# A change to a kernel

A Trainium2 kernel in raw Bass. Each change is traced through the code before it is run; then its result is given, and at the end why.

## The inputs

From the reference program:

~~~python
D_MODEL = 1024
BATCH = 1
SEQ = 256
DEPTH = 2
GRID_W = 64
CTX_LEN = 256
HEAD_DIM = 64
ATTN_SCALE = HEAD_DIM ** -0.5
BLOCK = 128
N_MIX_HEADS = D_MODEL // HEAD_DIM
A_HEADS = N_MIX_HEADS // 2
A_KV_HEADS = A_HEADS // 4
A_WINDOW = 128
B_HEADS = N_MIX_HEADS - A_HEADS
NA_KH_MAX = 8
NA_KW = 16
NA_QCOLS = 16
NA_KCOLS = 32
C_HEADS = D_MODEL // (2 * HEAD_DIM)
C_VDIM = 2 * HEAD_DIM
ROPE_THETA = 10000.0
ROPE_AXIS_DIM = HEAD_DIM // 2
FF_DIM = 256 * math.ceil(8 * D_MODEL / (3 * 256))
N_EXPERTS = 8
TOP_K = 2
EXPERT_FF = 7 * D_MODEL // 2
LN_EPS = 1e-5
N_EVEN = (DEPTH + 1) // 2
N_ODD = DEPTH // 2
DN_ALPHA = (2 * DEPTH) ** 0.25
DN_BETA = (8 * DEPTH) ** -0.25
MASK_VALUE = -1e30
A_Q = A_HEADS * HEAD_DIM
A_KV = A_KV_HEADS * HEAD_DIM
B_W = B_HEADS * HEAD_DIM
AB_SPLITS = [A_Q, A_Q + A_KV, A_Q + 2 * A_KV, A_Q + 2 * A_KV + B_W, A_Q + 2 * A_KV + 2 * B_W]
AB_IN = A_Q + 2 * A_KV + 3 * B_W
AB_OUT = A_Q + B_W
C_QK = C_HEADS * 2 * HEAD_DIM
~~~

The reference program's inputs, by name, type and shape:

~~~text
x: float32 [1, 256, 1024]
c: float32 [1, 1024]
ctx: float32 [1, 256, 1024]
c_ctx: float32 [1024]
w_mod: float32 [2, 1024, 6144]
b_mod: float32 [2, 6144]
ln_g: float32 [2, 2, 1024]
ln_b: float32 [2, 2, 1024]
w_in_ab: float32 [1, 1024, 2304]
w_out_ab: float32 [1, 1024, 1024]
sink_a: float32 [1, 8]
rpb_b: float32 [1, 8, 15, 31]
w_in_c: float32 [1, 1024, 3072]
w_out_c: float32 [1, 1024, 1024]
lam_c: float32 [1, 4, 64]
subln_c: float32 [1, 128]
w_ffn_up: float32 [1, 1024, 5632]
w_ffn_down: float32 [1, 2816, 1024]
w_router: float32 [1, 1024, 8]
w_exp_up: float32 [1, 8, 1024, 7168]
w_exp_down: float32 [1, 8, 3584, 1024]
~~~

## The kernel

This version passes the check below. Parts that the changes do not touch are left out, as marked.

~~~python
import math
from contextlib import ExitStack
import numpy as np
import concourse.bass as bass
from concourse import mybir
F32 = mybir.dt.float32
F32R = mybir.dt.float32r
U32 = mybir.dt.uint32
I32 = mybir.dt.int32
ALU = mybir.AluOpType
ACT = mybir.ActivationFunctionType
AX = mybir.AxisListType
P = 128
D = 1024
# ... lines 15 to 17 left out
BLK = 4
# ... lines 19 to 38 left out
SCALE = HD ** -0.5
# ... lines 40 to 47 left out
MRING = 8
# ... lines 49 to 53 left out
NS = 3
BIG = 2 * P
SLOTS = BIG + NS * LANE
# ... lines 57 to 95 left out
def item_constants():
# ... lines 97 to 111 left out
    cm[:, M_3N:M_3N + NE] = NS * n[:NE]
    cm[:, M_NI:M_NI + NI] = n
    for j in range(NS):
        cm[:, M_SLOT + j * NI:M_SLOT + (j + 1) * NI] = NS * n + j
    return cm
def trunk(nc, x, ctx_in, vecs, consts, item_consts, w_mod, ln_g, ln_b, w_in_ab, w_out_ab, sink_a, rpb, w_in_c,
          w_out_c, lam_c, subln, w_up, w_down, w_router, w_eup, w_edown, out):
    ctx = ExitStack()
    with ctx:
        base = 16512
        def sb(name, shape, dt, off):
            return nc.alloc_sbuf_tensor_at(name, shape, dt, offset=base + off)
        def sem(name):
            return ctx.enter_context(nc.semaphore(name))
        K = 1024
        X = sb("X", [P, BLK, D], F32, 0)
# ... lines 128 to 137 left out
        VT = sb("VT", [P, 160], F32, o); o += 640
        ST = sb("ST", [P, KT, LANE], F32, o); o += 1024
        MODC = sb("MODC", [P, DEPTH, 48, 2], F32, o); o += 768
        SINK = sb("SINK", [P, A_HEADS], F32, o); o += 32
        LAMP = sb("LAMP", [P, 4 * HD], F32, o); o += 1024
        SUBC = sb("SUBC", [P, 1], F32, o); o += 32
        SM = sb("SM", [P, 384], F32, o); o += 1536
# ... lines 145 to 169 left out
        GATE = sb("GATE", [P, 2, D], F32, R0 + 64 * K)
# ... lines 171 to 174 left out
        NST = EFT // 4
        up_order = [(0, "g", 0), (0, "g", 1), (1, "g", 0), ("big", "g", 0),
                    (1, "g", 1), (2, "g", 0), (2, "g", 1), ("big", "g", 1),
                    (0, "u", 0), (0, "u", 1), (1, "u", 0), ("big", "u", 0),
                    (1, "u", 1), (2, "u", 0), (2, "u", 1), ("big", "u", 1)]
        order = [(who, what, st, kh) for st in range(NST) for who, what, kh in up_order]
        order += [(who, "d", st, 0) for st in range(NST) for who in (0, 1, "big", 2)]
        order += [(who, "d", st, 1) for st in range(NST) for who in (0, "big", 1)]
        order += [(2, "d", st, 1) for st in range(NST)]
        CPI = len(order)
        BPI = 6 * NST
        SPI = CPI - BPI
        big_at = [q for q, o in enumerate(order) if o[0] == "big"]
        small_at = [q for q, o in enumerate(order) if o[0] != "big"]
        assert CPI % MRING == 0 and len(big_at) == BPI
        FS = sb("FS", [P, KT, NS * LANE], F32, 0)
# ... lines 191 to 196 left out
        BH = sb("BH", [P, 2, CW], F32R, 60 * K)
        RAWA = sb("RAWA", [P, 4, CW], F32, 76 * K)
        RAWAL = sb("RAWAL", [P, 4, CW], F32R, 76 * K)
# ... lines 200 to 205 stand in the diff
        GS = sb("GS", [P, NS, EFT, LANE], F32, R0 + 40 * K)
        o = R0 + 40 * K + 4 * NS * EFT * LANE
        MT = sb("MT", [P, 2, 512], F32, o); o += 4096
        AF = sb("AF", [P, 2, 512], F32, o); o += 4096
        TL = sb("TL", [P, 2, 4, BIG], F32R, o - 8192)
        SSIL = sb("SSIL", [P, NS, P], F32, o); o += 4 * NS * P
        assert o <= R0 + 60 * K
        CM = sb("CM", [P, CM_ALL], F32, R0 + 60 * K)
# ... lines 214 to 222 stand in the diff
        MX = lambda g: SM[:, (g % 2) * 8:(g % 2) * 8 + 8]
        MM = lambda g: SM[:, 16 + (g % 2) * 4:20 + (g % 2) * 4]
        NM = lambda g: SM[:, 24 + (g % 2) * 4:28 + (g % 2) * 4]
        SU = lambda g: SM[:, 32 + (g % 2) * 4:36 + (g % 2) * 4]
        SD = lambda g: SM[:, 40 + (g % 2) * 4:44 + (g % 2) * 4]
        SE = lambda g: SM[:, 48 + (g % 2) * 4:52 + (g % 2) * 4]
        RI = lambda g: SM[:, 56 + (g % 2) * 4:60 + (g % 2) * 4]
        LT = SM[:, 64:72]
        LAM = SM[:, 72:73]
        SS = lambda q: SM[:, 256 + 16 * q:264 + 16 * q]
        SR2 = lambda q: SM[:, 264 + 16 * q:272 + 16 * q]
        ST6 = SM[:, 96:144].rearrange("p (b s) -> p b s", b=4)
        MV = SM[:, 144:152].rearrange("p (b s) -> p b s", b=4)
        SV = SM[:, 152:156]
        SQ = SM[:, 156:160]
        RS = SM[:, 160:164]
        NMR = SM[:, 164:168]
        M8 = SM[:, 176:192].rearrange("p (b e) -> p b e", b=2)
        IF = SM[:, 192:208].rearrange("p (b e) -> p b e", b=2)
        DIF, EXD, SUD = SM[:, 208:210], SM[:, 210:212], SM[:, 212:214]
        WTOP = SM[:, 214:218].rearrange("p (b r) -> p b r", b=2)
        OH = SM[:, 288:320].rearrange("p (b r e) -> p b r e", b=2, r=2)
        OHW = SM[:, 320:352].rearrange("p (b r e) -> p b r e", b=2, r=2)
        MASKS = SR[:, 0:16].rearrange("p (b e) -> p b e", b=2)
        MASKP = SR[:, 16:144].rearrange("p (b c) -> p b c", b=2)
        POS = SR[:, 144:288].rearrange("p (b c) -> p b c", b=2)
        KEYC, RANK, PRES0, PRES, NIT, IDXC = (SR[0:NC, 288 + i:289 + i] for i in range(6))
        KEYR, CMPR = SR[0:NC, 296:304], SR[0:NC, 304:312]
# ... lines 251 to 256 stand in the diff
        def mod_row(n):
            if n < MOD_PRE:
                return ROWS_PRE[:, n % 2, :].rearrange("p (j q) -> p j q", j=4)
# ... lines 260 to 271 left out
        for nh in range(2):
# ... lines 273 to 275 left out
        for st in range(FT // 2):
# ... lines 277 to 280 left out
        for nh, u, nk, k0 in units:
# ... lines 282 to 287 left out
        for nh in range(2):
# ... lines 289 to 291 left out
        for nh in range(2):
# ... lines 293 to 424 left out
        s_bused = sem("big_chunk_used")
# ... lines 426 to 437 left out
        s_y = sem("expert_out_copied")
        s_gtp = sem("return_matrix_in_psum")
        s_gtc = sem("return_matrix_ready")
        s_sc2 = sem("scattered_in_psum")
# ... lines 442 to 447 stand in the diff
        s_lame = sem("lambda_exp_done")
        s_dve = sem("vector_chain")
# ... lines 450 to 560 left out
        def expert_raw(q):
            slot = q % MRING
            return RAWA[:, slot, :] if slot < 4 else RAWB[:, slot - 4, :]
        def expert_low(q):
            slot = q % MRING
# ... lines 566 to 580 left out
        def small_used(who, what, st, h, i):
            return s_sused, i * SPI + (SPI + small_at.index(order.index((who, what, st, h))) + 1)
# ... lines 583 to 586 left out
        def _(sp):
# ... lines 588 to 590 left out
            def load_tokens(half):
                cols = slice(half * 512, (half + 1) * 512)
                for b in range(2):
                    sp.dma_start(X[:, b, cols], ctx_in[0, b * P:(b + 1) * P, cols]).then_inc(s_x[half], 16)
                    sp.dma_start(X[:, 2 + b, cols], x[0, b * P:(b + 1) * P, cols]).then_inc(s_x[half], 16)
# ... lines 596 to 637 left out
            for n, (b, half) in enumerate(((2, 0), (2, 1), (3, 0), (3, 1))):
                cols = slice(half * 512, (half + 1) * 512)
                sp.wait_ge(s_fin, n + 1)
                sp.dma_start(out[0, (b - 2) * P:(b - 1) * P, cols], X[:, b, cols]).then_inc(s_out, 16)
# ... lines 642 to 691 left out
        def _(pe):
            mm = nc.tensor.matmul
# ... lines 694 to 700 left out
            def mod_columns(n, bank):
                pe.wait_ge(s_modrow, n + 1)
                for j in range(4):
                    at = (mod_block(n) * 4 + j) * 2
# ... lines 705 to 776 left out
            def h_halves():
                for n, b in enumerate(ln_blocks(0)):
# ... lines 779 to 784 left out
                    for dt in range(KT):
                        bank, at = half_place(1, turn, dt)
# ... lines 787 to 790 left out
            def turn_latents(n):
# ... lines 792 to 796 left out
                for dt in range(KT):
                    bank, at = half_place(2, 0, dt)
# ... lines 799 to 802 left out
            def turn_context(part):
# ... lines 804 to 808 left out
                for dt in range(4 * part, 4 * part + 4):
                    bank, at = half_place(2, 1, dt)
# ... lines 811 to 1124 left out
            def router():
                pe.wait_ge(s_wr, 16)
                for k in (0, 4, 1, 5, 2, 6, 3, 7):
# ... lines 1128 to 1132 left out
                    last = mm(PS[lane:lane + LANE, 4, 0:SEQ], WR[:, k, :], F[:, k, CTX:TOK],
# ... lines 1134 to 1137 left out
                for b in range(2):
                    last = mm(PS[:, 5, b * NE:(b + 1) * NE], LSUM[:, b * P:(b + 1) * P], CM[:, M_SUM:M_SUM + NE],
# ... lines 1140 to 1144 left out
                for b in range(2):
                    mm(PS[0:NC, 3, 8:16], one[:, 0:NC], MASKS[:, b, :], start=(b == 0), stop=(b == 1))
                pe.wait_ge(s_rm, 2)
                for b in range(2):
                    last = mm(PS[0:NC, 3, 0:1], MASKP[:, b, :], one[:, 0:1], start=(b == 0), stop=(b == 1))
                last.then_inc(s_rk, 1)
                mm(PS[:, 2, 0:8], tri, MASKS[:, 0, :], start=True, stop=True)
                mm(PS[:, 2, 8:16], tri, MASKS[:, 1, :], start=True, stop=False)
                mm(PS[:, 2, 8:16], one, MASKS[:, 0, :], start=False, stop=True).then_inc(s_rk, 1)
                pe.wait_ge(s_pr, 1)
                mm(PS[0:NC, 3, 16:24], one[0:NC, 0:NC], CMPR, start=True, stop=True).then_inc(s_nd, 1)
                pe.wait_ge(s_pp, 1)
                mm(PS[0:NC, 3, 24:25], tri[0:NC, 0:NC], PRES, start=True, stop=True).then_inc(s_ix, 1)
                pe.wait_ge(s_isel, 1)
                n = (NS + 1) * NI
                mm(PS[0:1, 3, 32:32 + n], CM[0:NC, M_C:M_C + 1], CHOICE, start=True, stop=True)
                mm(PS[0:1, 3, 72:72 + n], CM[0:NC, M_E:M_E + 1], CHOICE, start=True, stop=True).then_inc(s_tb, 1)
            def gather_small(dt):
                for b in range(2):
                    last = mm(PS[:, 7 if dt < 4 else 6, dt % 4 * NS * LANE:(dt % 4 + 1) * NS * LANE],
                              X[:, 2 + b, dt * P:(dt + 1) * P], SEL[:, b, BIG:SLOTS], start=(b == 0), stop=(b == 1))
                if dt % 4 == 3:
                    last.then_inc(s_gsm, 1)
            def gather_big(dt):
                for b in range(2):
                    last = mm(PS[:, dt // 2, dt % 2 * BIG:(dt % 2 + 1) * BIG], X[:, 2 + b, dt * P:(dt + 1) * P],
# ... lines 1171 to 1173 left out
            def gather(i, dt):
                if dt >= 2:
                    pe.wait_ge(s_gev, i * KT + (dt - 1))
                for b in range(2):
                    last = mm(PS[:, 7 if dt % 2 == 0 else 1, 0:SLOTS], X[:, 2 + b, dt * P:(dt + 1) * P],
                              SEL[:, b, 0:SLOTS], start=(b == 0), stop=(b == 1))
                last.then_inc(s_gat, 1)
            def scatter(b, bank):
                for n in range(2 + NS):
# ... lines 1183 to 1195 stand in the diff
                pe.wait_ge(s_ln, ln_before[3])
                pe.wait_ge(s_gate, 12)
                for dt in range(KT):
# ... lines 1199 to 1202 left out
                def phases(i):
                    first = isinstance(i, int)
                    def big_up(st, what, kh):
# ... lines 1206 to 1210 left out
                        pe.wait_ge(s_blo, i * BPI + (BPI + a + 1))
# ... lines 1212 to 1218 left out
                        last.then_inc(s_bused, 1)
                    def small_up(st, j, what, kh):
                        n = 6 * st + 3 * (what == "u") + j
                        q = order.index((j, what, st, kh))
                        if kh == 0:
                            if n >= 2:
                                pe.wait_ge(s_sev, i * (6 * NST) + (n - 1))
                            elif not first:
                                pe.wait_ge(s_y, i * 10 + (6 + j))
                        pe.wait_ge(*expert_landed(q, i))
                        w = kview("m", expert_raw(q))
                        for k in range(4):
                            last = mm(PS[k * LANE:(k + 1) * LANE, 4 + n % 2, :],
# ... lines 1232 to 1234 left out
                    def small_turn(n):
# ... lines 1236 to 1238 left out
                        if n % 2 == 1:
                            if n == 7:
                                pe.wait_ge(s_bga, i * (2 * NST) + 2)
                            elif n in (9, 11, 15):
                                pe.wait_ge(s_gtc, i * 3 + {9: 1, 11: 2, 15: 3}[n])
# ... lines 1244 to 1247 left out
                        for ht in range(4):
                            last = nc.tensor.transpose(PS[:, turn_bank(n), ht * P:(ht + 1) * P],
                                                       SST[:, n % 3, ht * P:(ht + 1) * P], ident)
# ... lines 1251 to 1269 left out
                    def big_down(nh, st):
# ... lines 1271 to 1275 left out
                        pe.wait_ge(s_blo, i * BPI + (BPI + a + 1))
                        wh, wl = kview("m", BH[:, a % 2, :]), kview("m", expert_low(big_at[a]))
                        for k in range(4):
                            for s in range(2):
                                sl = slice(s * P, (s + 1) * P)
# ... lines 1281 to 1287 stand in the diff
                            if st == 0 and j < 2:
                                pe.wait_ge(s_sev, i * (6 * NST) + (6 * NST - 1 + j))
                            if st == 0 and j == 2:
# ... lines 1291 to 1296 stand in the diff
                            last = mm(PS[k * LANE:(k + 1) * LANE, 4 + j, :], GS[:, j, st * 4 + k, :], w[:, k, :],
                                      start=(st == 0), stop=(st == NST - 1))
                        last.then_inc(s_sused, 1)
                    def up():
# ... lines 1301 to 1304 left out
                        for st in range(NST):
# ... lines 1306 to 1313 left out
                            if st == 0 and not first:
                                pe.wait_ge(s_y, i * 10 + 10)
                                scatter(0, 6)
# ... lines 1317 to 1328 left out
                            if st == 0 and not first:
                                pe.wait_ge(s_sadd, i * (6 * NST) + 2)
                                scatter(1, 6)
# ... lines 1332 to 1341 left out
                                back_turn(1)
                            small_up(st, 2, "u", 1)
                            big_up(st, "u", 1)
# ... lines 1345 to 1371 stand in the diff
                                    pe.wait_ge(s_selb, i + 2)
                                    pe.wait_ge(s_myd, i * 4 + 2)
                                gather(i + 1, 2 * st)
# ... lines 1375 to 1387 stand in the diff
                phases(0)[0]()
                with pe.Fori(0, last_i) as i:
                    phases(i)[1](True)
# ... lines 1391 to 1404 left out
        def _(act):
# ... lines 1406 to 1417 left out
            def mod_row_out(n, bank):
                act.wait_ge(s_modused, 2 * n + 2)
                fn(mod_row(n), PS[:, bank, :].rearrange("p (j q) -> p j q", j=4), ACT.Copy)\
# ... lines 1421 to 1425 left out
            def modulate_first(half):
                act.wait_ge(s_xt, 4 * half + 4)
                act.wait_ge(s_modc, half + 1)
                for dt in (4 * half + 2, 4 * half + 3):
                    for s, lo in ((1, 0), (0, CTX)):
                        last = fn(F[:, dt, lo:lo + 256], F[:, dt, lo:lo + 256], ACT.Identity,
                                  bias=MODC[:, 0, dt, s:s + 1], scale=MODC[:, 0, 8 + dt, s:s + 1])
# ... lines 1433 to 1443 left out
            def h_phase(h):
                l, seg = h // 2, 3 * (h % 2)
                act.wait_ge(s_modc, 4 + MOD_ATT)
                for dt in range(KT):
                    act.wait_ge(s_hps, h_before[h] + dt + 1)
                    for s, lo in ((1, 0), (0, CTX)):
                        if h == 3 and s == 1:
                            continue
                        last = fn(F[:, dt, lo:lo + 256], PS[:, dt % 4, lo:lo + 256], ACT.Identity,
                                  bias=MODC[:, l, seg * 8 + dt, s:s + 1],
                                  scale=MODC[:, l, (seg + 1) * 8 + dt, s:s + 1])
                    last.then_inc(s_hf, 1)
            def h_router():
                act.wait_ge(s_modf, 1)
                act.wait_ge(s_hps, h_before[3] + 3)
                for dt in range(4):
                    fn(F[:, dt, CTX:TOK].rearrange("p (b q) -> p b q", b=2), PS[:, 0:2, dt * P:(dt + 1) * P],
                       ACT.Identity, bias=MODF[:, 0, dt:dt + 1], scale=MODF[:, 1, dt:dt + 1]).then_inc(s_hf, 1)
# ... lines 1462 to 1480 left out
            def attention0():
                gs = groups[0]
                def exps(gi, b, j):
# ... lines 1484 to 1486 left out
                    fn(probs0(gi)[:, j, 0:nk], probs0(gi)[:, j, 0:nk], ACT.Exp, bias=NM(gi)[:, j:j + 1],
# ... lines 1488 to 1517 left out
            def attention1():
                def exps(i):
                    gi = NG0 + i
                    for j in range(4):
                        act.wait_ge(s_nm, NG0 + 4 * i + j + 1)
                        fn(S[:, gi % 2, j, :], PS[:, S1_BANKS[j], :], ACT.Exp, bias=NM(gi)[:, j:j + 1],
                           scale=SCALE, accum_out=SU(gi)[:, j:j + 1]).then_inc(s_exp, 1)
# ... lines 1525 to 1529 left out
                def squares(i):
                    q, g = i // 4, i % 4
                    act.wait_ge(s_osb, i + 1)
                    for h in range(2):
                        at = 2 * g + h
                        fn(TQ[:, :], osb1(q)[:, at * P:(at + 1) * P], ACT.Square,
                           accum_out=SS(q)[:, at:at + 1]).then_inc(s_sqa, 1)
# ... lines 1537 to 1540 left out
                def block_hi(q):
                    b = 2 + q
                    for half in range(2):
                        act.wait_ge(s_otp, 2 * q + half + 1)
                        fn(HH[:, half * 4:half * 4 + 4, b * P:(b + 1) * P],
                           PS[:, turn1_bank(q, half), :].rearrange("p (j q) -> p j q", j=4), ACT.Copy,
                           scale=SUBC[:, :]).then_inc(s_oth, 1)
# ... lines 1548 to 1582 left out
            def modulate(h, turn, dts):
                l, seg = h // 2, 3 * (h % 2)
                half, toks = half_tokens(h, turn)
                for dt in dts:
                    act.wait_ge(s_hps, h_before[h] + turn * KT + min(dt // 2 * 2 + 2, KT))
                    bank, at = half_place(h, turn, dt)
                    fn(F[:, dt, toks], PS[:, bank, at:at + CTX], ACT.Identity,
                       bias=MODC[:, l, seg * 8 + dt, 1 - half:2 - half],
                       scale=MODC[:, l, (seg + 1) * 8 + dt, 1 - half:2 - half]).then_inc(s_hf, 1)
# ... lines 1592 to 1608 left out
            def norm_router():
                for i, b in enumerate(ln_blocks(2)):
# ... lines 1611 to 1613 left out
                    fn(X[:, b, :], X[:, b, :], ACT.Identity, bias=NMR[:, b:b + 1], scale=RS[:, b:b + 1])\
# ... lines 1615 to 1673 left out
            def gathered(i, dt):
                act.wait_ge(s_gat, i * KT + (dt + 1))
                ps = PS[:, 7 if dt % 2 == 0 else 1, 0:SLOTS]
                shift, scale = MODC[:, 1, 24 + dt, 0:1], MODC[:, 1, 32 + dt, 0:1]
                fn(FE[:, dt, :], ps[:, 0:BIG], ACT.Identity, bias=shift, scale=scale)
                fn(FS[:, dt, :], ps[:, BIG:SLOTS], ACT.Identity, bias=shift, scale=scale).then_inc(s_gev, 1)
# ... lines 1680 to 1683 left out
            def out_one(j, nh, i):
                if j == "big":
                    act.wait_ge(s_bused, i * BPI + (4 * NST + (nh + 1) * NST))
                    for s in range(2):
                        fn(YA[:, s, :], PS[:, 2 * nh + s, :], ACT.Copy).then_inc(s_y, 1)
# ... lines 1689 to 1694 stand in the diff
                last = fn(FS[:, dt, :], PS[:, 7 if dt < 4 else 6, dt % 4 * NS * LANE:(dt % 4 + 1) * NS * LANE],
                          ACT.Identity, bias=MODC[:, 1, 24 + dt, 0:1], scale=MODC[:, 1, 32 + dt, 0:1])
                if dt % 4 == 3:
# ... lines 1698 to 1700 left out
            for kh in range(2):
                for dt in (4 * kh, 4 * kh + 1):
                    act.wait_ge(s_gat, 4 * kh + 2)
                    fn(FE[:, dt, :], PS[:, dt // 2, dt % 2 * BIG:(dt % 2 + 1) * BIG], ACT.Identity,
                       bias=MODC[:, 1, 24 + dt, 0:1], scale=MODC[:, 1, 32 + dt, 0:1]).then_inc(s_gev, 2)
# ... lines 1706 to 1708 left out
            def phases(i):
                def big_hi(a):
                    act.wait_ge(*expert_landed(big_at[a], i))
                    if a >= 2 or not isinstance(i, int):
                        act.wait_ge(s_bused, i * BPI + (a - 1))
                    fn(BH[:, a % 2, :], expert_raw(big_at[a]), ACT.Copy).then_inc(s_bhi, 1)
                def big_silu(st):
                    act.wait_ge(s_bused, i * BPI + (4 * st + 2))
# ... lines 1717 to 1724 left out
                def big_product_hi(n):
                    st = n % NST
                    act.wait_ge(s_bused, i * BPI + (4 * NST + max(n - 1, 0)))
# ... lines 1728 to 1730 left out
                def small_copy(st, at):
                    n = 6 * st + at
                    act.wait_ge(*small_used(at % 3, "gu"[at // 3], st, 1, i))
                    if n >= 3:
                        act.wait_ge(s_stp, i * (6 * NST) + (n - 2))
                    fn(SST[:, n % 3, :], PS[:, 4 + n % 2, :], ACT.Copy).then_inc(s_sev, 1)
# ... lines 1737 to 1739 left out
                def back_copy(part):
                    act.wait_ge(s_gtp, i * 3 + (part + 1))
                    n = 2 if part < 2 else 1
                    fn(BACK[:, 2 * part:2 * part + n, :],
                       PS[:, 6, 0:n * 2 * P].rearrange("p (n q) -> p n q", n=n), ACT.Copy).then_inc(s_gtc, 1)
# ... lines 1745 to 1769 left out
                    big_product_hi(0)
                def down(more):
                    for nh in range(2):
# ... lines 1773 to 1782 stand in the diff
                                big_copy(NST - 1, 0)
                                big_copy(NST - 1, 1)
# ... lines 1785 to 1790 stand in the diff
                    out_one(1, 1, i)
                    out_one("big", 1, i)
                    for dt in range(KT):
# ... lines 1794 to 1796 left out
                    out_one(2, 1, i)
# ... lines 1798 to 1808 left out
        def _(dve):
# ... lines 1810 to 1814 left out
            def link(ins):
                ins.then_inc(chain_sem[0], 1)
                chain[0] += 1
                dve.wait_ge(chain_sem[0], term[0] + chain[0])
            def split(upto):
                for c in range(done[0], min(upto, C_MOE)):
                    dve.wait_ge(s_hi, c + 1)
                    n = width(c)
                    v.tensor_tensor(WL[:, c % 2, 0:n], raw("weight", c)[:, 0:n], WH[:, c % 2, 0:n].bitcast(F32),
                                    ALU.subtract).then_inc(s_lo, 1)
# ... lines 1825 to 1828 left out
            for l in range(DEPTH):
                for seg in (1, 4):
                    at = VT[:, l * 48 + seg * 8:l * 48 + seg * 8 + 8]
                    link(v.tensor_scalar(at, at, 1.0, None, ALU.add))
            mod_batches = [0]
            def mod_columns(n0, n1, bank):
# ... lines 1835 to 1838 left out
                ps = PS[:, bank, nb * 2:ne * 2].rearrange("p (n s) -> p n s", s=2)
                v.tensor_tensor(MODC[:, l, nb:ne, :], ps, VT[:, l * 48 + nb:l * 48 + ne].unsqueeze(2)
                                .to_broadcast([P, ne - nb, 2]), ALU.add).then_inc(s_modc, 1)
            def first_columns(half, bank):
# ... lines 1843 to 1845 left out
                v.tensor_tensor(pick(MODC[:, 0, 0:16, :].rearrange("p n s -> p (n s)"), 2), pick(PS[:, bank, 0:32], 2),
                                pick(VT[:, 0:16], 1).to_broadcast([P, 2, 4, 2]), ALU.add).then_inc(s_modc, 1)
            def first_split(half):
                for j in range(4):
                    dt = 4 * half + j
                    if j < 2:
                        for s, lo in ((1, 0), (0, CTX)):
                            last = v.tensor_scalar(F[:, dt, lo:lo + 256], F[:, dt, lo:lo + 256], MODC[:, 0, 8 + dt, s:s + 1],
# ... lines 1854 to 1858 left out
                    v.tensor_tensor(HL[:, dt, :], F[:, dt, :], HH[:, dt, :].bitcast(F32),
                                    ALU.subtract).then_inc(s_hr, 1)
# ... lines 1861 to 1872 left out
            prod = SM[:, 240:368].rearrange("p (a c) -> p a c", a=2)
            link(v.tensor_tensor(prod, lp[:, :, 0, :], lp[:, :, 1, :], ALU.mult))
            v.reduce_sum(LT[:, 0:2], prod, AX.X).then_inc(s_lam, 1)
# ... lines 1876 to 1882 left out
            def fold(l, seg, j):
                g, b = (VT[:, 112 + 8 * (2 * j + r):120 + 8 * (2 * j + r)].unsqueeze(2).to_broadcast([P, KT, 2])
                        for r in range(2))
                shift, scale = (MODC[:, l, 8 * (seg + r):8 * (seg + r + 1), :] for r in range(2))
                tmp = SM[:, 368:384].rearrange("p (k s) -> p k s", s=2)
                link(v.tensor_tensor(tmp, scale, b, ALU.mult))
                link(v.tensor_tensor(shift, shift, tmp, ALU.add))
                return v.tensor_tensor(scale, scale, g, ALU.mult)
            def h_split(h, turn, ks):
                    half, toks = half_tokens(h, turn)
                    for k in ks:
                        dve.wait_ge(s_hf, h_before[h] + turn * KT + k + 2)
                        link(v.tensor_copy(HH[:, k:k + 2, toks], F[:, k:k + 2, toks]))
                        v.tensor_tensor(HL[:, k:k + 2, toks], F[:, k:k + 2, toks],
                                        HH[:, k:k + 2, toks].bitcast(F32), ALU.subtract).then_inc(s_hr, 1)
# ... lines 1898 to 1914 left out
            def attention0():
# ... lines 1916 to 1918 left out
                def front(gi, b, g):
                    nk = n_keys(0, b)
                    two = b >= 2
                    for j in range(4):
# ... lines 1923 to 1927 left out
                        if two:
                            add = CN[:, C_MA + (b - 2) * SEQ:C_MA + (b - 1) * SEQ] if g < 2 else \
                                BIAS[:, b - 2, 4 * (g - 2) + j, :]
                            v.tensor_tensor_reduce(out=probs0(gi)[:, j, CTX:TOK], in0=PS[:, u % 2, CTX:TOK], in1=add,
                                                   scale=SCALE, scalar=-3e38, op0=ALU.add, op1=ALU.max,
# ... lines 1933 to 1966 left out
                def block_lo(i):
# ... lines 1968 to 1970 left out
                    v.tensor_tensor(HL[:, 2 * g:2 * g + 2, b * P:(b + 1) * P],
                                    PS[:, 4 + i % 2, 0:256].rearrange("p (j q) -> p j q", j=2),
                                    hd.bitcast(F32), ALU.subtract).then_inc(s_otr, 1)
# ... lines 1974 to 1990 left out
            def attention1():
# ... lines 1992 to 2027 left out
                def block_lo(q):
                    b = 2 + q
                    for half in range(2):
                        dve.wait_ge(s_oth, NG0 + 2 * q + half + 1)
                        dst = slice(half * 4, half * 4 + 4)
                        v.scalar_tensor_tensor(HL[:, dst, b * P:(b + 1) * P],
                                               PS[:, turn1_bank(q, half), :].rearrange("p (j q) -> p j q", j=4),
                                               SUBC[:, :], HH[:, dst, b * P:(b + 1) * P].bitcast(F32),
                                               ALU.mult, ALU.subtract).then_inc(s_otr, 1)
# ... lines 2037 to 2057 left out
            def residual_block(p, nh, b, between=None):
# ... lines 2059 to 2066 left out
                gate = GATE3[:, half] if p == 3 else GATE[:, b // 2, half]
# ... lines 2068 to 2079 left out
            def scale(p, n):
# ... lines 2081 to 2109 left out
            def norm_router():
# ... lines 2111 to 2113 left out
                def scale(b):
# ... lines 2115 to 2128 left out
            def fold_router():
                g, b = (VT[:, 112 + 8 * (4 + r):120 + 8 * (4 + r)] for r in range(2))
                shift, scale = (MODC[:, 1, 8 * (3 + r):8 * (4 + r), 0] for r in range(2))
                link(v.tensor_tensor(MODF[:, 0, :], scale, b, ALU.mult))
                v.tensor_tensor(MODF[:, 0, :], MODF[:, 0, :], shift, ALU.add)
                v.tensor_tensor(MODF[:, 1, :], scale, g, ALU.mult).then_inc(s_modf, 1)
# ... lines 2135 to 2163 left out
            def product_lo(i):
# ... lines 2165 to 2168 left out
                v.tensor_tensor(down_lo(i)[:, 0:nk, :], GT[:, k0:k0 + nk, :], down_hi(i)[:, 0:nk, :].bitcast(F32),
                                ALU.subtract).then_inc(s_gl, 1)
# ... lines 2171 to 2204 left out
            v.memset(SM[:, 244:245], 0.0).then_inc(s_blo, BPI)
            v.memset(SM[:, 245:246], 0.0).then_inc(s_y, 10)
            v.memset(SM[:, 246:247], 0.0).then_inc(s_sused, SPI)
# ... lines 2208 to 2220 left out
            v.tensor_tensor(DIF, M8[:, :, 1], M8[:, :, 0], ALU.subtract).then_inc(s_gx, 1)
# ... lines 2222 to 2227 left out
            link(v.reduce_sum(RANK, CMPR, AX.X))
            v.tensor_scalar(CMPR, CM[0:NC, M_NI:M_NI + NE], RANK, PRES0, ALU.is_le, ALU.mult).then_inc(s_pr, 1)
            v.tensor_scalar(CHOICE[:, NS * NI:], CM[0:NC, M_NI:M_NI + NI], RANK, CM[0:NC, M_T0:M_T0 + 1],
# ... lines 2231 to 2238 left out
            link(v.reduce_sum(NIT, KEYR, AX.X))
# ... lines 2240 to 2246 left out
            v.tensor_scalar(CHOICE[:, 0:NS * NI], CM[0:NC, M_SLOT:M_SLOT + NS * NI], IDXC, PRES,
# ... lines 2248 to 2250 left out
            n = (NS + 1) * NI
# ... lines 2252 to 2256 left out
            def select(i, ready=None):
# ... lines 2258 to 2260 left out
                for b in range(2):
                    for j in range(NS):
# ... lines 2263 to 2270 left out
            def select_weighted(i):
                c, e = slot_loads(i, TC, NC), slot_loads(i, TE, NE - 1)
                dve.wait_ge(s_gat, i * KT + KT)
                for b in range(2):
                    v.tensor_scalar(SEL[:, b, 0:BIG], CM[:, M_IOTA:M_IOTA + BIG], POS[:, b, bass.ds(c[3], 1)],
                                    GW[:, b, bass.ds(e[3], 1)], ALU.is_equal, ALU.mult)
                    for j in range(NS):
# ... lines 2278 to 2281 left out
            def gathered_lo(i, kh):
                dve.wait_ge(s_heh, i * 2 + (kh + 1))
                half = slice(4 * kh, 4 * kh + 4)
                v.tensor_tensor(LE[:, half, :], FE[:, half, :], HE[:, half, :].bitcast(F32),
                                ALU.subtract).then_inc(s_he, 1)
            def add_back(part, bank, count):
                dve.wait_ge(s_sc2, count)
                v.tensor_tensor(ACC[part][:, :], ACC[part][:, :], PS[:, bank, :], ALU.add).then_inc(s_myd, 1)
            def blend(n, nh):
                b, half = 2 + n, slice(nh * 512, (nh + 1) * 512)
                if (n, nh) == (0, 0):
                    dve.wait_ge(s_myd, last_i * 4 + 4 - 2)
                    dve.wait_ge(s_gate, 12)
                link(v.tensor_tensor(TMP3[:, :], ACC[2 * n + nh][:, :], GATE3[:, half], ALU.mult))
# ... lines 2296 to 2309 stand in the diff
                    link(v.tensor_tensor(half, half, PS[:, (7, 1)[n], :], ALU.add))
                    link(v.bn_stats(ST6[:, n, 6:12], half))
                    link(v.bn_aggr(MV[:, n, :], ST6[:, n, :]))
                    v.tensor_scalar(SV[:, n:n + 1], MV[:, n, 1:2], EPS, None, ALU.add).then_inc(s_var, 1)
                dve.wait_ge(s_lnr3, 32)
                for n in range(2):
                    xb = X[:, 2 + n, :]
                    link(v.scalar_tensor_tensor(xb, xb, MV[:, n, 0:1], LNR3[:, 0, :], ALU.subtract, ALU.mult))
                    dve.wait_ge(s_std, 11 + n)
                    link(v.reciprocal(RS[:, n:n + 1], SQ[:, n:n + 1]))
                    for h in range(2):
                        cols = slice(h * 512, (h + 1) * 512)
                        v.scalar_tensor_tensor(X[:, 2 + n, cols], X[:, 2 + n, cols], RS[:, n:n + 1], LNR3[:, 1, cols],
# ... lines 2323 to 2339 left out
            v.tensor_tensor(expert_low(big_at[0]), expert_raw(big_at[0]), BH[:, 0, :].bitcast(F32), ALU.subtract)\
# ... lines 2341 to 2346 left out
            def phases(i):
                first = isinstance(i, int)
                def big_lo(a):
                    dve.wait_ge(s_bhi, i * BPI + (a + 1))
                    v.tensor_tensor(expert_low(big_at[a]), expert_raw(big_at[a]), BH[:, a % 2, :].bitcast(F32),
                                    ALU.subtract).then_inc(s_blo, 1)
                def big_product(st):
                    dve.wait_ge(s_bused, i * BPI + (4 * st + 4))
# ... lines 2355 to 2359 left out
                def big_product_lo(n):
# ... lines 2361 to 2366 left out
                    v.tensor_tensor(TL[:, n % 2, :, :], GA[:, 4 * st:4 * st + 4, :], TH[:, n % 2, :, :].bitcast(F32),
                                    ALU.subtract).then_inc(s_tl, 1)
                def small_add(n, dst):
                    dve.wait_ge(s_stp, i * (6 * NST) + (n + 1))
                    v.tensor_reduce(dst, PS[:, turn_bank(n), :].rearrange("p (k l t) -> p k t l", k=4, l=4), AX.X, ALU.add)\
# ... lines 2372 to 2403 left out
                    big_product_lo(0)
                    small_product(NST - 1, 2)
                def down(more):
# ... lines 2407 to 2415 stand in the diff
                                add_back(0, 7, i * 4 + 1)
                            if (nh, st) == (1, 2):
                                add_back(2, 0, i * 4 + 2)
                            if not more and nh == 1 and 3 <= st:
                                blend(*((0, 0), (1, 0), (0, 1), (1, 1))[st - 3])
                    if not more:
                        last_sums(i)
                        return
                    if more:
# ... lines 2425 to 2461 left out
~~~

## The check

Each version is built for the chip and then run in the instruction-level simulator with its race detector on. The run must end, and the outputs must be finite and agree with the reference within bounds. A version can fail by a data race, a semaphore race, a deadlock, NaN or inf, wrong values, a read of memory that it has not written, or a refusal by the build. The simulator fills memory that was never written with NaN and refuses most reads of bytes that still belong to an earlier tile. The race detector takes semaphore waits and drains, with what follows from them, as order. Queue order serves between TensorE's matmuls and transposes, except in the row-tile case below; on another engine it does not order a compute instruction's write after an earlier compute instruction's read, whatever the distance. It also counts as data races, when nothing orders them, two engines on one PSUM bank and 32-partition quadrant, reads included; two matmuls from different row tiles of one tiling mode into one bank and quadrant; and two Pool instructions in which different Q7 cores both read or both write the same 16 partitions, the cores being counted from each operand's start partition. A wait on an engine's compute instruction covers its earlier compute instructions. Most reads of SBUF or PSUM bytes last written under another tensor's name are refused, padding included.

## Change 1, to the kernel above

~~~diff
--- before.py
+++ after.py
@@ -200,6 +200,9 @@
         GATE3 = sb("GATE3", [P, D], F32, R0 + 32 * K)
         TMP3 = sb("TMP3", [P, 512], F32, R0 + 36 * K)
         BACK = sb("BACK", [P, 5, 2 * P], F32, 112 * K + 512)
+        BACKR = sb("BACKR", [P, 5, 2 * P], F32R, 112 * K + 512)
+        YLO = sb("YLO", [P, 4, 512], F32R, 0)
+        YG = sb("YG", [P, 4, 512], F32, 0)
         RAWB = sb("RAWB", [P, MRING - 4, CW], F32, R0)
         RAWBL = sb("RAWBL", [P, MRING - 4, CW], F32R, R0)
         LNR3 = sb("LNR3", [P, 2, D], F32, 92 * K)
@@ -214,9 +217,12 @@
         o = R0 + 60 * K + 4 * CM_ALL + (-4 * CM_ALL) % 32
         SR = sb("SR", [P, 368], F32, o); o += 4 * 368
         TAB = sb("TAB", [1, 96], I32, o); o += 4 * 96
-        SST = sb("SST", [P, 3, 512], F32, o); o += 6144
-        YA = sb("YA", [P, 2, 512], F32, o); o += 4096
-        YS = sb("YS", [P, NS, 512], F32, o); o += 6144
+        SST = sb("SST", [P, 3, 512], F32, o)
+        YLX = sb("YLX", [P, 512], F32R, o); o += 6144
+        YA = sb("YA", [P, 2, 512], F32, o)
+        YAH = sb("YAH", [P, 2, 512], F32R, o); o += 4096
+        YS = sb("YS", [P, NS, 512], F32, o)
+        YSH = sb("YSH", [P, NS, 512], F32R, o); o += 6144
         assert o <= R0 + 82624, o - R0
         o = 112 * K + 512 + 5 * 2 * P * 4
         ACC = [sb(f"ACC{i}", [P, 512], F32, at) for i, at in enumerate((108 * K, 110 * K, R0 + 82624, o))]
@@ -251,6 +257,7 @@
         CHOICE = SR[0:NC, 320:320 + (NS + 1) * NI]
         MODF = SM[:, 352:368].rearrange("p (g k) -> p g k", g=2)
         GW = SM[:, 224:240].rearrange("p (b e) -> p b e", b=2)
+        SLOTW = lambda n: SM[:, 368 + n:369 + n]
         PS = ctx.enter_context(nc.psum_tensor("PS", [P, 8, 512], F32))
         fbias = nc.dram_tensor("bias_rows", [B_HEADS * DR, GRID_W, ZL], F32, kind="Internal").ap()
         ident = CN[:, C_ID:C_ID + P]
@@ -442,6 +449,9 @@
         s_myd = sem("expert_out_added")
         s_dve2 = sem("vector_chain_after_experts")
         s_yg = sem("expert_out_gated")
+        s_back01 = sem("back_made_zero_or_one")
+        s_yh = sem("gated_out_hi_ready")
+        s_ylo = sem("weighted_out_lo_ready")
         s_fin = sem("output_half_ready")
         s_out = sem("output_stored")
         s_lam = sem("lambda_exp_input")
@@ -1183,13 +1193,24 @@
                     y = YA[:, n, :] if n < 2 else YS[:, n - 2, :]
                     last = mm(PS[:, bank, :], BACK[:, n, b * P:(b + 1) * P], y, start=(n == 0), stop=(n == 1 + NS))
                 last.then_inc(s_sc2, 1)
+            def scatter_split(bank, b, n, start):
+                hi = YAH[:, n, :] if n < 2 else YSH[:, n - 2, :]
+                lo = YLO[:, n, :] if n < 4 else YLX[:, :]
+                at = BACKR[:, n, b * P:(b + 1) * P]
+                mm(PS[:, bank, :], at, hi, start=start, stop=False)
+                return mm(PS[:, bank, :], at, lo, start=False, stop=(n == 1 + NS))
+            def scatter_first_half(b, bank):
+                for n in range(2 + NS):
+                    last = scatter_split(bank, b, n, n == 0)
+                last.then_inc(s_sc2, 1)
             def scatter_last(sources):
                 for bank, b in ((7, 0), (1, 1)):
                     for n in sources:
-                        y = YA[:, n, :] if n < 2 else YS[:, n - 2, :]
-                        last = mm(PS[:, bank, :], BACK[:, n, b * P:(b + 1) * P], y, start=(n == 0), stop=(n == 1 + NS))
-                    if sources[-1] == 1 + NS:
-                        last.then_inc(s_sc2, 1)
+                        if n == 1 + NS:
+                            mm(PS[:, bank, :], BACK[:, n, b * P:(b + 1) * P], YS[:, n - 2, :], start=False, stop=True)\
+                                .then_inc(s_sc2, 1)
+                        else:
+                            scatter_split(bank, b, n, n == 0)
             def experts():
                 pe.wait_ge(s_tab, 1)
                 pe.wait_ge(s_sel, 1)
@@ -1281,7 +1302,7 @@
                                 last = mm3(PS[:, 2 * nh + s, :], TH[:, n % 2, k, sl], TL[:, n % 2, k, sl],
                                            wh[:, k, :], wl[:, k, :], st == 0 and k == 0, st == NST - 1 and k == 3)
                         last.then_inc(s_bused, 1)
-                    def small_down(nh, st, j):
+                    def small_down(nh, st, j, more):
                         q = order.index((j, "d", st, nh))
                         if nh == 0:
                             pe.wait_ge(s_smul, i * (3 * NST) + (3 * st + j + 1))
@@ -1291,6 +1312,8 @@
                                 pe.wait_ge(s_bga, i * (2 * NST) + 2 * NST - 1)
                         elif st == 0:
                             pe.wait_ge(s_y, i * 10 + 10 + (1, 2, 5)[j])
+                            if not more:
+                                pe.wait_ge(s_ylo, (1, 2, 5)[j])
                         pe.wait_ge(*expert_landed(q, i))
                         w = kview("m", expert_raw(q))
                         for k in range(4):
@@ -1345,27 +1368,35 @@
                             small_turn(n + 4)
                     def down(more):
                         for st in range(NST):
-                            small_down(0, st, 0)
-                            small_down(0, st, 1)
+                            small_down(0, st, 0, more)
+                            small_down(0, st, 1, more)
                             if st == 0:
                                 small_turn(6 * NST - 1)
                             big_down(0, st)
                             if st == 0:
                                 big_turn(NST - 1, 0)
                                 big_turn(NST - 1, 1)
-                            small_down(0, st, 2)
+                            small_down(0, st, 2, more)
                         for st in range(NST):
-                            small_down(1, st, 0)
-                            small_down(1, st, 1)
+                            small_down(1, st, 0, more)
+                            small_down(1, st, 1, more)
                             big_down(1, st)
                             if st == 1:
                                 pe.wait_ge(s_gtc, i * 3 + 3)
                                 pe.wait_ge(s_y, i * 10 + 15)
-                                scatter(0, 7)
+                                if more:
+                                    scatter(0, 7)
+                                else:
+                                    pe.wait_ge(s_back01, 1)
+                                    pe.wait_ge(s_ylo, 5)
+                                    scatter_first_half(0, 7)
                             if st == 2:
-                                scatter(1, 0)
+                                if more:
+                                    scatter(1, 0)
+                                else:
+                                    scatter_first_half(1, 0)
                         for st in range(NST):
-                            small_down(1, st, 2)
+                            small_down(1, st, 2, more)
                             if more and st < 4:
                                 if st == 0:
                                     pe.wait_ge(s_sel, i + 2)
@@ -1375,13 +1406,13 @@
                                 gather(i + 1, 2 * st + 1)
                             if not more and st == 3:
                                 pe.wait_ge(s_myd, i * 4 + 1)
-                                pe.wait_ge(s_yg, 2)
+                                pe.wait_ge(s_ylo, 7)
                                 scatter_last((0, 1))
                             if not more and st == 5:
-                                pe.wait_ge(s_yg, 4)
+                                pe.wait_ge(s_ylo, 9)
                                 scatter_last((2, 3))
                         if not more:
-                            pe.wait_ge(s_yg, 5)
+                            pe.wait_ge(s_ylo, 10)
                             scatter_last((4,))
                     return up, down
                 last_i = last_load(pe)
@@ -1689,6 +1720,19 @@
                 else:
                     act.wait_ge(*small_used(j, "d", NST - 1, nh, i))
                     fn(YS[:, j, :], PS[:, 4 + j, :], ACT.Copy).then_inc(s_y, 1)
+            def out_first_half(j, i):
+                act.wait_ge(s_back01, 1)
+                if j == "big":
+                    act.wait_ge(s_bused, i * BPI + 5 * NST)
+                    for s in range(2):
+                        fn(YAH[:, s, :], PS[:, s, :], ACT.Identity, bias=SM[:, 373:374], scale=SLOTW(s)).then_inc(s_y, 1)
+                else:
+                    act.wait_ge(*small_used(j, "d", NST - 1, 0, i))
+                    fn(YSH[:, j, :], PS[:, 4 + j, :], ACT.Identity, bias=SM[:, 373:374], scale=SLOTW(2 + j)).then_inc(s_y, 1)
+            def out_last_hi(n):
+                act.wait_ge(s_yg, n + 1)
+                hi = YAH[:, n, :] if n < 2 else YSH[:, n - 2, :]
+                fn(hi, YG[:, n, :], ACT.Identity, bias=SM[:, 373:374], scale=SLOTW(n)).then_inc(s_yh, 1)
             act.wait_ge(s_tab, 1)
             for dt in range(KT):
                 act.wait_ge(s_gsm, dt // 4 + 1)
@@ -1773,10 +1817,11 @@
                         for st in range(NST):
                             n = nh * NST + st
                             if (nh, st) == (1, 0):
-                                out_one(0, 0, i)
-                                out_one(1, 0, i)
-                                out_one("big", 0, i)
-                                out_one(2, 0, i)
+                                for j in (0, 1, "big", 2):
+                                    if more:
+                                        out_one(j, 0, i)
+                                    else:
+                                        out_first_half(j, i)
                             if n + 1 < 2 * NST:
                                 big_hi(4 * NST + n + 1)
                             if n == 0:
@@ -1785,6 +1830,8 @@
                             if n + 1 < 2 * NST:
                                 big_product_hi(n + 1)
                     if not more:
+                        for n in range(4):
+                            out_last_hi(n)
                         fn(SM[:, 247:248], SM[:, 246:247], ACT.Sqrt)
                         return
                     out_one(0, 1, i)
@@ -2296,14 +2343,36 @@
                 link(v.scalar_tensor_tensor(X[:, b, half], X[:, b, half], ALPHA, TMP3[:, :], ALU.mult, ALU.add))
                 if nh == 0:
                     link(v.bn_stats(ST6[:, n, 0:6], X[:, b, half]))
+            def back_weights(i):
+                dve.wait_ge(s_gtc, i * 3 + 3)
+                link(v.memset(SM[:, 373:374], 0.0))
+                link(v.reduce_sum(SM[:, 368:373], BACK[:, :, :], AX.X))
+                v.tensor_scalar(BACKR[:, :, :], BACK[:, :, :], 0.0, None, ALU.not_equal).then_inc(s_back01, 1)
+            def first_half_lo(n, i):
+                dve.wait_ge(s_y, i * 10 + 10 + (3, 4, 1, 2, 5)[n])
+                ps = PS[:, n, :] if n < 2 else PS[:, 2 + n, :]
+                hi = YAH[:, n, :] if n < 2 else YSH[:, n - 2, :]
+                lo = YLO[:, n, :] if n < 4 else YLX[:, :]
+                v.scalar_tensor_tensor(lo, ps, SLOTW(n), hi.bitcast(F32), ALU.mult, ALU.subtract).then_inc(s_ylo, 1)
+            def last_lo(n):
+                dve.wait_ge(s_yh, n + 1)
+                hi = YAH[:, n, :] if n < 2 else YSH[:, n - 2, :]
+                v.scalar_tensor_tensor(YLO[:, n, :], YG[:, n, :], SLOTW(n), hi.bitcast(F32), ALU.mult, ALU.subtract)\
+                    .then_inc(s_ylo, 1)
             def last_sums(i):
                 gate = GATE3[:, 512:1024]
                 dve.wait_ge(s_bused, i * BPI + BPI)
                 for s in range(2):
-                    v.tensor_tensor(YA[:, s, :], PS[:, 2 + s, :], gate, ALU.mult).then_inc(s_yg, 1)
-                for j in range(NS):
+                    v.tensor_tensor(YG[:, s, :], PS[:, 2 + s, :], gate, ALU.mult).then_inc(s_yg, 1)
+                for s in range(2):
+                    last_lo(s)
+                for j in range(NS - 1):
                     dve.wait_ge(*small_used(j, "d", NST - 1, 1, i))
-                    v.tensor_tensor(YS[:, j, :], PS[:, 4 + j, :], gate, ALU.mult).then_inc(s_yg, 1)
+                    v.tensor_tensor(YG[:, 2 + j, :], PS[:, 4 + j, :], gate, ALU.mult).then_inc(s_yg, 1)
+                    last_lo(2 + j)
+                dve.wait_ge(*small_used(NS - 1, "d", NST - 1, 1, i))
+                v.scalar_tensor_tensor(YS[:, NS - 1, :], PS[:, 3 + NS, :], SLOTW(1 + NS), gate, ALU.mult, ALU.mult)\
+                    .then_inc(s_ylo, 1)
                 for n in range(2):
                     half = X[:, 2 + n, 512:1024]
                     dve.wait_ge(s_sc2, i * 4 + 3 + n)
@@ -2407,9 +2476,14 @@
                     for nh in range(2):
                         for st in range(NST):
                             n = nh * NST + st
+                            if (nh, st) == (1, 0) and not more:
+                                for slot in (2, 3, 0, 1, 4):
+                                    first_half_lo(slot, i)
                             if n + 1 < 2 * NST:
                                 big_lo(4 * NST + n + 1)
                                 big_product_lo(n + 1)
+                            if (nh, st) == (0, 1) and not more:
+                                back_weights(i)
                             if (nh, st) == (1, 0) and more:
                                 select(i + 1, i * 3 + 3)
                             if (nh, st) == (1, 1):
~~~

### Trace

1. Hunks in diff order.
 - New names: `BACKR` (F32R) over `BACK` at 112K+512; `YLO` (F32R) and `YG` (F32), 8 KiB each, both at offset 0.
 - `YLX` over `SST` slot 0, `YAH` over `YA`, `YSH` over `YS`.
 - `SLOTW(n)` is `SM[:, 368+n]`.
 - Semaphores `s_back01`, `s_yh`, `s_ylo`.
 - PE: `scatter_split`, `scatter_first_half`, and a rewritten `scatter_last` in which source 4 stays a plain F32 matmul on `BACK` and `YS`. `small_down` gets `more` and a wait on `s_ylo`. The final `down` scatters into banks 7, 0 and 7/1 from split operands.
 - ACT: `out_first_half` replaces four `out_one` calls when `more` is false; `out_last_hi` runs for n = 0..3.
 - DVE: `back_weights`, `first_half_lo`, `last_lo`, and a new start of `last_sums`.

2. Operands and small columns. `SLOTW(0..4)` is SM 368..372, and the zero bias is 373. SM is 384 wide, so they fit. The printed earlier user is `tmp = SM[:, 368:384]` in `fold`, under the same name. `back_weights` links the memset and the `reduce_sum` of `BACK[:, :, :]` from [P,5,256] to [P,5], then writes `BACKR` and increments `s_back01`. The link puts both SM writes before that increment. ACT begins `out_first_half` with `wait_ge(s_back01, 1)`, so bias and scale are written in time. ScalarE and VectorE may read PSUM, and every new output is SBUF; each `scalar_tensor_tensor` has at most one PSUM tensor. The operands are legal.

3. Is `BACK` complete when it is converted? `dve.wait_ge(s_gtc, i * 3 + 3)` covers the three `back_copy` parts (2+2+1 sources), so all five are copied. Both the sum and the `not_equal` read `BACK` as it was last written, under `BACK`. The conversion comes after the linked reduction, so the weights are taken from the unconverted values. No scatter of this item precedes it: the first one stands at nh 1, st 1. That closes on the `s_gtc` wait and the link.

4. First-half order. ACT goes j = 0, 1, big, 2, so beyond base `i*10+10` the `s_y` counts are: slot 2 at 1, slot 3 at 2, slots 0 and 1 at 3 and 4, slot 4 at 5. The DVE waits `(3, 4, 1, 2, 5)[n]` match. DVE runs slots 2, 3, 0, 1, 4, so `s_ylo` 1 means slot 2, 2 means slot 3, 5 means slot 4. PE waits `(1, 2, 5)[j]` before restarting banks 4, 5, 6. Each matches, and ACT and DVE never read one bank together, because DVE waits for the ACT instruction on it.

5. Could these waits form a cycle? At (1,0) DVE waits up to `s_y` +15, which needs `small_used(2, "d", 5, 0)`. PE reaches it after `big_down(0, 5)`, a = 29, whose `big_lo` DVE issued at n = 4; `big_lo(30)` went out at n = 5. PE's `small_down(1, 0, 0)` needs only `s_ylo` 1. No printed edge loops back.

6. First-half scatter. It waits `s_gtc`, `s_y` +15, `s_back01` 1 and `s_ylo` 5. `YAH`, `YSH`, `YLO[0..3]`, `YLX` and `BACKR` are each written and read under one name. `YLX` lands on `SST` slot 0. The last small transpose, `small_turn(6 * NST - 1)`, is in nh 0, st 0 on PE, and the PE matmuls behind `s_y` follow it. Bank 0 was read by ACT and DVE before `s_ylo` 5. Ordered.

7. Offset 0 holds `FS` (8 × 96 × 4 = 3072 bytes) and the context half of X. The last `FS` readers are the up matmuls, well before the first `YLO` write. The names declared in lines 191 to 196 are left out, so whether one still lives in the first 8 KiB is not visible. Output tokens are X[:, 2:4], starting at 8192, outside the new buffers.

8. Second half. `last_sums` waits `s_bused` at `i*BPI+BPI`. That is `big_down(1, 5)`, issued on PE after both first-half scatters, so overwriting `YLO`/`YG` and, through `s_yg`, `YAH`/`YSH` is ordered. Slot 0: DVE writes `YG[:, 0]`; ACT waits `s_yg` 1, writes `YAH[:, 0]` and increments `s_yh`; `last_lo(0)` waits `s_yh` 1, reads `YG[:, 0]` under its own name and writes `YLO[:, 0]` in place. Slots 1, 2, 3 repeat this with counts 2, 3, 4. `s_ylo` goes 6, 7, 8, 9; PE waits 7 and 9. Slot 4 writes `YS[:, 2, :]` and raises it to 10, which PE awaits. All counts reach their targets.

9. Values: a matrix of 0 and 1, with the weight moved into the slot rows, gives the same product if each slot row has one nonzero. For source 4 the weight enters through `SLOTW(1 + NS)`, bank `3 + NS` is 6, and the matrix bytes are the 0/1 ones, so numerically the sum is right. Which name carries those bytes still needs tracing.

10. Names of the last scatter. `scatter_last((4,))` issues `mm(PS[:, bank, :], BACK[:, n, b * P:(b + 1) * P], YS[:, n - 2, :], ...)`. `YS[:, 2, :]` was last written under `YS` by `last_sums`: good. For `BACK[:, 4, ...]`, the last writer is `v.tensor_scalar(BACKR[:, :, :], BACK[:, :, :], 0.0, ...)`, covering all five sources. After it, does anything write `BACK` again? The only printed writer is `back_copy`, whose three parts were already counted before `back_weights`, and the final item has no next. So the matmul reads bytes last written under `BACKR` through the name `BACK`, which the check refuses. It is the only new read that crosses names: the others use `BACKR`, or `.bitcast(F32)` on the hi tensor's own handle.

11. Could it be avoided? The read is unconditional in the `not more` path, for banks 7 and 1. The `s_ylo` 10 wait orders it but leaves the name alone.

12. Weighing: semaphores, banks and counts close on the printed lines, and the unseen tensors near offset 0 are a minor doubt. The foreign-name read of `BACK` is certain on every schedule, once the final item reaches its fifth source. Forecast: the run should be stopped there with a refused read of another tensor's bytes.

Verdict before the run: it reads memory that it has not written, or goes out of bounds (chance of passing: 6 in 100).

### Result

The version read memory that it had not written, or went out of bounds.

~~~text
RuntimeError: Attempt to read data for sbuf tensor BACK_105 (id: 62) accessed memory that's potentially conflicting with
  - BACKR_106 (line 123, 
~~~

## Trying a fix

Step 10 found it: `BACK_105` is the matmul operand of source 4, and `BACKR_106` is the later writer; the message is cut after line 123 of that second entry. The repair tried here reads those bytes through `BACKR` as F32; the other scatters in the `not more` path already use `BACKR`.

~~~diff
--- before.py
+++ after.py
@@ -1208,5 +1208,6 @@
                     for n in sources:
                         if n == 1 + NS:
-                            mm(PS[:, bank, :], BACK[:, n, b * P:(b + 1) * P], YS[:, n - 2, :], start=False, stop=True)\
+                            mm(PS[:, bank, :], BACKR[:, n, b * P:(b + 1) * P].bitcast(F32), YS[:, n - 2, :],
+                               start=False, stop=True)\
                                 .then_inc(s_sc2, 1)
                         else:
~~~

The operand now carries the name of its last writer, and the bitcast keeps the matmul plain F32 beside `YS`. Its bytes are 0 and 1, with the weight already in `YS[:, 2, :]`. No count, address or instruction changes. What remains is a fault hidden behind the refusal, such as a race on the 8 KiB at offset 0 or a value error from the split; the counts recounted on the printed lines make that unlikely. Chance of passing: 87 in 100.

The patched version passed the check.

The pass confirms that the run and its outputs stay within the check once source 4 reads through `BACKR`; it was not run on a chip. The patch only quiets the check: address, bytes, F32 product and order are as before, and no overlap or part of the change is given up. The doubt about offset 0 rested on left-out lines, and this pass settles it for the simulator.

## Why change 1 failed

The rule that decides is the check's own: most reads of bytes last written under another tensor's name are refused, and this matmul's read of `BACK` is one of them. Before the change `back_copy` was the only printed writer of these bytes and every scatter read them under its name, `BACK`.

A chip would not be harmed by the refused read: the bytes are the intended zeros and ones, and PE had already waited on `s_back01`.

The trace in hindsight. The forecast was right, by the true cause. Step 10 decided it, following the last writer's name of `BACK[:, 4, ...]`. Two steps miscount `NST`: `EXPERT_FF` is 3584, which makes 28 tiles of 128, so `NST = EFT // 4` is 7, taking `EFT` (its line is left out) as that tile count. The four `blend` calls at `st - 3` agree.

Step 5 says "`big_down(0, 5)`, a = 29"; the last one of nh 0 is `big_down(0, 6)`, a = 34, and its `big_lo` is issued at n = 5, with `big_lo(35)` at n = 6. The count that step 5 writes as `small_used(2, "d", 5, 0)` is likewise `small_used(2, "d", 6, 0)`. The absence of a cycle survives. Step 8 says "`big_down(1, 5)`" for `i*BPI+BPI`; it is `big_down(1, 6)`, still after both scatters.

Step 7 left tensors near offset 0 open, their lines being left out; the patched version's pass settles that doubt for the simulator.

To carry over. When a change writes bytes through another tensor's name, whatever its dtype, list every read of those bytes up to their next write, the untouched full-precision ones included, and check that each uses the last writer's name or a bitcast of it.
